# A change to a kernel

A Trainium2 kernel in raw Bass. Each change is traced through the code before it is run; then its result is given, and at the end why.

## The inputs

From the reference program:

~~~python
D_MODEL = 1024
BATCH = 1
SEQ = 256
DEPTH = 2
HEAD_DIM = 64
N_HEADS_A = 8
N_HEADS_B = 8
D_ATTN = (N_HEADS_A + N_HEADS_B) * HEAD_DIM
D_ATTN_IN = 3 * D_ATTN + N_HEADS_B
MOBA_BLOCK = 256
MOBA_TOPK = 3
MOBA_QCHUNK = 32
FOX_QBLOCK = 128
REL_BUCKETS = 32
REL_MAX_DIST = 128
SGU_CHUNK = 128
SGU_GROUPS = 8
SGU_WIDTH = D_MODEL
D_FF = 2816
PLE_DIM = 256
N_EVEN = (DEPTH + 1) // 2
N_ODD = DEPTH // 2
DN_ALPHA = (2.0 * DEPTH) ** 0.25
DN_BETA = (8.0 * DEPTH) ** -0.25
LN_EPS = 1e-5
NEG_INF = -1e30
kernel_name = "hybrid_moba_fox_gmlp_macaron_deepnorm"
_drawn_inputs = setup_inputs
def setup_inputs(seed: int = 0) -> dict:
    key = jax.random.key(seed)
    ks = jax.random.split(key, 20)
    D = D_MODEL
    def nrm(k, shape, s):
        return jax.random.normal(k, shape, jnp.float32) * s
    return {
        "x": nrm(ks[0], (BATCH, SEQ, D), 1.0),
        "p": nrm(ks[1], (DEPTH, BATCH, SEQ, PLE_DIM), 1.0),
        "ln_g": 1.0 + nrm(ks[2], (DEPTH, 3, D), 0.02),
        "ln_b": nrm(ks[3], (DEPTH, 3, D), 0.02),
        "ffn_w_gate": nrm(ks[4], (DEPTH, 2, D, D_FF), D ** -0.5),
        "ffn_w_up": nrm(ks[5], (DEPTH, 2, D, D_FF), D ** -0.5),
        "ffn_w_down": nrm(ks[6], (DEPTH, 2, D_FF, D), DN_BETA * D_FF ** -0.5),
        "attn_w_in": nrm(ks[7], (N_EVEN, D, D_ATTN_IN), D ** -0.5),
        "attn_b_f": jax.random.uniform(ks[8], (N_EVEN, N_HEADS_B), jnp.float32, 2.0, 6.0),
        "attn_w_out": nrm(ks[9], (N_EVEN, D_ATTN, D), DN_BETA * D_ATTN ** -0.5),
        "rel_bias": nrm(ks[10], (REL_BUCKETS, N_HEADS_A), 0.5),
        "sgu_w_in": nrm(ks[11], (N_ODD, D, 2 * SGU_WIDTH), D ** -0.5),
        "sgu_b_in": nrm(ks[12], (N_ODD, 2 * SGU_WIDTH), 0.02),
        "sgu_ln_g": 1.0 + nrm(ks[13], (N_ODD, SGU_WIDTH), 0.02),
        "sgu_ln_b": nrm(ks[14], (N_ODD, SGU_WIDTH), 0.02),
        "sgu_w_s": nrm(ks[15], (N_ODD, SGU_GROUPS, SGU_CHUNK, SGU_CHUNK), SGU_CHUNK ** -0.5),
        "sgu_b_s": 1.0 + nrm(ks[16], (N_ODD, SGU_GROUPS, SGU_CHUNK), 0.1),
        "sgu_w_out": nrm(ks[17], (N_ODD, SGU_WIDTH, D), DN_BETA * SGU_WIDTH ** -0.5),
        "ple_w_proj": nrm(ks[18], (DEPTH, PLE_DIM, D), PLE_DIM ** -0.5),
        "ple_w_gate": nrm(ks[19], (DEPTH, D, D), D ** -0.5),
    }
def setup_inputs(seed=0):
    import zlib
    import numpy as np
    out = dict(_drawn_inputs(seed))
    spreads = {}
    factors = {'rel_bias': 3.184, 'sgu_b_in': 8.0, 'sgu_ln_g': 8.0, 'sgu_ln_b': 8.0, 'sgu_b_s': 2.843}
    for name, (base, spread) in spreads.items():
        noise = np.random.default_rng([zlib.crc32(name.encode()), seed]).standard_normal(out[name].shape)
        drawn = base * np.exp(spread * noise) if base else spread * noise
        out[name] = __import__('jax').numpy.asarray(drawn.astype(out[name].dtype))
    for name, factor in factors.items():
        out[name] = (out[name] * factor).astype(out[name].dtype)
    return out
~~~

## The kernel

This version passes the check below. Parts that the changes do not touch are left out, as marked.

~~~python
import math
from contextlib import ExitStack
import numpy as np
import concourse.bass as bass
from concourse import mybir
F32 = mybir.dt.float32
F32R = mybir.dt.float32r
ALU = mybir.AluOpType
ACT = mybir.ActivationFunctionType
AXX = mybir.AxisListType.X
P = 128
D = 1024
S = 256
HALVES = S // P
KB = D // P
FF = 2816
FC = 256
NCH = FF // FC
HD = 64
HEADS = 8
PLE = 256
DEPTH = 2
ALPHA = (2.0 * DEPTH) ** 0.25
EPS = 1e-5
WARM = 7
NEG = -1e30
SCALE = HD ** -0.5
BUCKETS = 32
PHASES = [("ffn", 0, 0), ("attn", 0, 1), ("ffn", 0, 2), ("ple", 0, 0),
          ("ffn", 1, 0), ("sgu", 1, 1), ("ffn", 1, 2), ("ple", 1, 0)]
SGU_ORDER = [2, 3, 0, 1]
PAIR = [(0, 0), (1, 0), (0, 1), (1, 1)]
ATTN_ORDER = [
    ("g", 0, 0), ("half1",), ("flip",), ("g", 0, 1), ("turn", 0, 0), ("forget",),
    ("g", 1, 0), ("turn", 0, 1), ("exp",), ("g", 1, 1), ("turn", 1, 0), ("log",),
    ("g", 2, 0), ("pT", 0), ("turn", 1, 1), ("g", 2, 1), ("cT",),
    ("g", 3, 0), ("pT", 1), ("head", 0), ("g", 3, 1), ("turn", 3, 0), ("head", 1), ("head", 2),
    ("g", 4, 0), ("turn", 3, 1), ("head", 3), ("head", 4),
    ("g", 4, 1), ("turn", 4, 0), ("head", 5), ("head", 6),
    ("g front", 5, 0), ("turn", 4, 1), ("head", 7), ("g back", 5, 0), ("head", 8),
    ("g front", 5, 1), ("head", 9), ("g back", 5, 1), ("head", 10),
] + [("head", n) for n in range(HEADS + 3, 2 * HEADS + 1)] + [
    ("out front", 0, 0, 4), ("head", 2 * HEADS + 1),
    ("out front", 1, 0, 2), ("oT", 0), ("out front", 1, 2, 4), ("oT", 1)]
PROJ_AT = HEADS + 3
# ... lines 46 to 60 left out
        for key, bank in banks:
# ... lines 62 to 64 left out
P_PHASE = 6
def p_use(k, c, h):
    return 1 if k == P_PHASE and c >= 2 - h else 0
def phase_bases():
    per = {"ffn": dict(g=NCH, d=NCH, u=NCH, t=NCH + 2, v=NCH + 2, a=2 * NCH, x=4, r=4, ln=1),
           "attn": dict(g=9, d=0, u=6, t=6 + HEADS + 1 + 2, v=4, a=0, x=8, r=4, ln=1),
           "sgu": dict(g=6, d=0, u=4, t=2 + 2, v=4, a=8, x=8, r=4, ln=2),
           "ple": dict(g=2, d=1, u=2, t=2, v=2, a=4, x=4, r=0, ln=0)}
# ... lines 73 to 83 left out
def build(nc, bucket_onehot, x_in, p_in, ln_g, ln_b, w_gate, w_up, w_down, attn_w_in, attn_b_f, attn_w_out,
# ... lines 85 to 91 left out
    def g_used(m):
        return 2 * m + 3 if isinstance(m, int) and m in pair_firsts else 2 * m + 2
    bias_rows = nc.dram_tensor("bias_rows", (HEADS, 512), F32, kind="Internal").ap()
    with ExitStack() as ctx:
        def sb(name, shape, dt=F32, where=ctx):
            return where.enter_context(nc.sbuf_tensor(name, shape, dt))
        def sem(name):
            return ctx.enter_context(nc.semaphore(name))
# ... lines 100 to 139 left out
            d_hi = sb("d_hi", [P, 2, 2, D], F32R, region)
            d_lo = sb("d_lo", [P, 2, 2, D], F32R, region)
        with ExitStack() as region:
            qT = sb("qT", [P, HEADS, S], where=region)
            kT = sb("kT", [P, HEADS, S], where=region)
            v_att = sb("v_att", [P, HALVES, 2 * 512], where=region)
            head_c = sb("head_c", [HEADS, 2048], where=region)
        bias_rev = v_att
        proj0 = bias_tab[:, :].rearrange("p (h j n) -> p h j n", h=2, j=2)
        with ExitStack() as region:
            u_sgu = sb("u_sgu", [P, HALVES, D], where=region)
            v_sgu = sb("v_sgu", [P, HALVES, D], where=region)
            ws_tok = sb("ws_tok", [P, HEADS, P], where=region)
            ws_T = sb("ws_T", [P, HEADS, P], where=region)
        region_end = sb("region_tail", [P, 2, 2 * D + 2 * D])
        del region_end
        causal = sb("causal", [P, S])
        causal_c = sb("causal_c", [P, 2, 384])
        rel_sb = sb("rel_sb", [BUCKETS, HEADS])
        onehot_sb = probs[0:BUCKETS, :, :].rearrange("p a b -> p (a b)")[:, 0:512]
        bias_row_sb = logits[0:HEADS, :, :].rearrange("p a b -> p (a b)")[:, 0:512]
        c_hi = sb("c_hi", [HEADS, S + P], F32R)
        c_lo = sb("c_lo", [HEADS, S + P], F32R)
        sel_r = sb("sel_r", [HEADS, HEADS * P], F32R)
        lf = head_c[:, :].rearrange("p (n s) -> p n s", s=S)
        acc = [ctx.enter_context(nc.psum_tensor(f"acc{h}", [P, 2, 512], F32)) for h in range(2)]
        gu = [ctx.enter_context(nc.psum_tensor(f"gu{h}", [P, 512], F32)) for h in range(2)]
        tp = [ctx.enter_context(nc.psum_tensor(f"tp{h}", [P, 512], F32)) for h in range(2)]
        heads_out = [[acc[1][:, 0, :], acc[1][:, 1, :]], [gu[0][:, :], gu[1][:, :]]]
        raw_a, raw_b, raw_d = sem("raw_a"), sem("raw_b"), sem("raw_d")
        high_a, high_b, high_d = sem("high_a"), sem("high_b"), sem("high_d")
        raw_q = [sem("raw_q0"), sem("raw_q1"), sem("raw_q2"), sem("raw_q3")]
        high_q, split_q = sem("high_q"), sem("split_q")
        split_a, split_b, split_d = sem("split_a"), sem("split_b"), sem("split_d")
        g_done = sem("g_done")
        d_first = sem("d_first")
        d_done = sem("d_done")
        gu_taken = [sem("gu_taken0"), sem("gu_taken1")]
        tp_full = [sem("tp_full0"), sem("tp_full1")]
        tp_hi = [sem("tp_hi0"), sem("tp_hi1")]
        tp_taken = [sem("tp_taken0"), sem("tp_taken1")]
        act_done = sem("act_done")
        tok_ready = sem("tok_ready")
        acc_read = sem("acc_read")
        x_loaded, p_loaded = [sem("x_loaded0"), sem("x_loaded1")], sem("p_loaded")
        ln_loaded = sem("ln_loaded")
        var_ready, rstd_ready = sem("var_ready"), sem("rstd_ready")
        step = sem("step")
        const_ready, pool_step = sem("const_ready"), sem("pool_step")
        bias_in, bias_mm, bias_sb, bias_st, bias_ld, bias_flip, bias_done = (
            sem("bias_in"), sem("bias_mm"), sem("bias_sb"), sem("bias_st"), sem("bias_ld"), sem("bias_flip"),
# ... lines 191 to 194 left out
        s_full, s_taken, p_ready, pv_done = sem("s_full"), sem("s_taken"), sem("p_ready"), sem("pv_done")
# ... lines 196 to 226 left out
        def _(sp):
            def load_half(n, k, c, part):
                raw, loaded, split = ((rawA, raw_a, split_a), (rawB, raw_b, split_b))[part]
                if isinstance(n, int) and n == 1:
                    sp.wait_ge(split_q, 2 * part + 2)
                else:
                    sp.wait_ge(split, n - 1)
                for b, cols, src in g_source(k, c, part):
                    sp.dma_start(raw[:, b, cols], src).then_inc(loaded, 16)
            def load_d(m, src):
                if not (isinstance(m, int) and m == 0):
                    sp.wait_ge(split_d, m)
                sp.dma_start(rawD[:, :, :], src).then_inc(raw_d, 16)
            def load_x(h):
                sp.dma_start(x_tok[:, h, :], x_in[0, h * P:(h + 1) * P, :]).then_inc(x_loaded[h], 16)
            load_x(0)
            for quarter in range(4):
# ... lines 244 to 246 left out
                for b, cols, src in g_source(0, 0, part):
                    sp.dma_start((rawA, rawB)[part][:, ks, cols], src[:, ks]).then_inc(raw_q[quarter], 16)
            for k, (kind, i, s) in enumerate(PHASES):
                g0, d0 = bases[k]["g"], bases[k]["d"]
                chunks = {"ffn": NCH, "attn": 9, "sgu": 6, "ple": 2}[kind]
                def load_next(c, part):
                    if c + 1 < chunks:
                        load_half(g0 + c + 1, k, c + 1, part)
                    elif k + 1 < len(PHASES):
                        load_half(g0 + c + 1, k + 1, 0, part)
# ... lines 257 to 284 left out
        def _(pe):
            def product(dst, hi, lo, w_hi, w_lo, first=True, last=True):
                for b in range(len(hi)):
                    pe.matmul(dst, hi[b], w_hi[b], start=first and b == 0, stop=False)
                    pe.matmul(dst, hi[b], w_lo[b], start=False, stop=False)
                    done = pe.matmul(dst, lo[b], w_hi[b], start=False, stop=last and b == len(hi) - 1)
                return done
            def g_piece(slot, h, dst, k_from, k_to):
                tok = slice(h * P, (h + 1) * P)
                ks = range(k_from, k_to)
                return product(dst, [xT_hi[:, b, tok] for b in ks], [xT_lo[:, b, tok] for b in ks],
                               [g_hi[:, slot, b, :] for b in ks], [g_lo[:, slot, b, :] for b in ks],
                               first=k_from == 0, last=k_to == KB)
            def g_product(n, slot, h, dst, operand_wait=None, between=None, parts=(0, 1)):
                for part in parts:
                    if operand_wait is not None:
                        operand_wait(part, h)
                    if h == 0:
                        pe.wait_ge((split_a, split_b)[part], n)
                    done = g_piece(slot, h, dst, 4 * part, 4 * part + 4)
                    if part == 0 and between is not None:
                        between()
                done.then_inc(g_done, 1)
            def g_first(dst, turn_1):
                for quarter in range(4):
                    pe.wait_ge(split_q, quarter + 1)
                    if quarter == 3:
                        turn_1()
                    done = g_piece(0, 0, dst, 2 * quarter, 2 * quarter + 2)
                done.then_inc(g_done, 1)
            def bank_free(bank, uses):
                if not (isinstance(uses, int) and uses == 0):
                    pe.wait_ge(gu_taken[bank], uses)
            def d_product(m, slot, h, hi, lo, first, last, js=(0, 1)):
                pe.wait_ge(split_d, m + 1)
                for j in js:
                    cols = slice(512 * j, 512 * j + 512)
                    done = product(acc[h][:, j, :], [hi[:, b, :] for b in range(2)],
                                   [lo[:, b, :] for b in range(2)],
                                   [d_hi[:, slot, b, cols] for b in range(2)],
                                   [d_lo[:, slot, b, cols] for b in range(2)], first=first, last=last)
                    if j == 0 and last:
                        done.then_inc(d_first, 1)
                if 1 in js:
                    done.then_inc(d_done, 1)
            def transposes(bank, use, srcs):
                if not (isinstance(use, int) and use == 0):
                    pe.wait_ge(tp_taken[bank], use)
                for q, src in enumerate(srcs):
                    rows = src.shape[0]
                    done = pe.transpose(tp[bank][0:src.shape[1], rows * q:rows * q + rows], src,
                                        ident[0:rows, 0:rows])
                done.then_inc(tp_full[bank], 1)
            def token_transposes(src, h, use, needs):
                for j in range(2):
                    pe.wait_ge(*needs[j])
                    transposes(j, use, [src[:, h, 512 * j + P * q:512 * j + P * q + P] for q in range(4)])
            def xT_block_wait(use):
                return lambda j, h: pe.wait_ge(tp_taken[j], use[h] + 1)
            def ln_turn_block(h, j, x0, use):
                pe.wait_ge(tok_ready, x0 + 2 * h + j + 1)
                transposes(j, use[h], [x_tok[:, h, 512 * j + P * q:512 * j + P * q + P] for q in range(4)])
            def ln_turn(h, x0, use):
                for j in range(2):
                    ln_turn_block(h, j, x0, use)
            def g_product_turning(n, slot, h, dst, operand_wait, turn_block):
                for part, ks in ((0, 4), (1, KB - 1)):
                    operand_wait(part, h)
                    if h == 0:
                        pe.wait_ge((split_a, split_b)[part], n)
                    g_piece(slot, h, dst, 4 * part, ks)
                turn_block(0)
                g_piece(slot, h, dst, KB - 1, KB).then_inc(g_done, 1)
                turn_block(1)
            pe.wait_ge(const_ready, 1)
            use = (0, 1)
            token_transposes(x_tok, 0, 0, [(x_loaded[0], 16)] * 2)
            for _ in range(WARM):
                pe.matmul(acc[0][:, 0, 0:P], ident[:, :], ident[:, :], start=True, stop=True)
            def half1():
                token_transposes(x_tok, 1, 1, [(x_loaded[1], 16)] * 2)
            half1_block = None
            for k, (kind, i, s) in enumerate(PHASES):
                B = bases[k]
                g0, d0, u0, t0, x0, a0 = (B[q] for q in ("g", "d", "u", "t", "x", "a"))
                x_wait = xT_block_wait(use)
                if kind == "ffn":
                    def up(c, cs, h, between=None, operand_wait=None):
                        bank_free(h, u0 + c)
                        g_product(g0 + c, (g0 + cs) % 2, h, gu[h][:, :], operand_wait, between)
                    def turn(c, cs, h):
                        pe.wait_ge(gu_taken[h], u0 + c + 1)
                        transposes(h, t0 + c + p_use(k, cs, h), [stage[:, h, FC + P * b:FC + P * b + P] for b in range(2)])
                    def down(c, cs, h, js=(0, 1)):
                        pe.wait_ge(tp_taken[h], t0 + c + (2 if k == P_PHASE and cs >= 1 else 1))
                        if k == 0 and cs == 0 and h == 1:
                            pe.wait_ge(bias_sb, 1)
                        at = 2 if h == 1 and cs == NCH - 1 else h
                        d_product(d0 + c, (d0 + cs) % 2, h, hT_hi[:, at], hT_lo[:, at], first=cs == 0,
                                  last=cs == NCH - 1, js=js)
                    def chunk(c, cs):
                        up(c, cs, 0)
                        turn(c - 1, cs - 1, 1)
                        down(c - 1, cs - 1, 0)
                        up(c, cs, 1)
                        turn(c, cs, 0)
                        down(c - 1, cs - 1, 1)
# ... lines 392 to 401 left out
                    if k == 0:
                        pe.wait_ge(bias_in, 32)
                        pe.matmul(acc[1][0:HEADS, 1, :], rel_sb[:, :], onehot_sb, start=True,
                                  stop=True).then_inc(bias_mm, 1)
                    turn(0, 0, 0)
                    chunk(1, 1)
# ... lines 408 to 429 left out
                    def half1(x0=x0, use=use):
                        ln_turn(1, x0, use)
                    def half1_block(j, x0=x0, use=use):
                        ln_turn_block(1, j, x0, use)
                if kind == "ple":
                    for n, (j, h) in enumerate(PAIR):
                        if n < 2:
                            bank_free(j, u0)
# ... lines 438 to 454 left out
                        if n == 1 and i == 1:
                            half1()
                            d_product(d0, d0 % 2, 0, pT_hi[:, 0], pT_lo[:, 0], first=True, last=True)
                        if n == 2 and i == 1:
                            d_product(d0, d0 % 2, 1, pT_hi[:, 1], pT_lo[:, 1], first=True, last=True)
                    use = (t0, t0 + 1)
                    def half1(x0=x0, use=use):
                        ln_turn(1, x0, use)
                if kind == "attn":
                    def scores(n):
                        g, hh, sl = n // HEADS, n % HEADS, n % 2
                        rows, blk = slice(HD * (hh % 2), HD * (hh % 2) + HD), 4 * g + hh // 2
                        if n == 0:
                            pe.wait_ge(f_arg, 1)
                        if hh == 0:
                            for b in range(2):
                                pe.wait_ge(tp_taken[b], t0 + tp_of[("turn", 3 * g + 1, b)][1] + 1)
                        if n >= 2:
                            pe.wait_ge(s_taken, n - 1)
                        if n == HEADS:
                            pe.wait_ge(const_ready, 4)
                        if g == 1:
                            for start, c_part in ((True, c_hi), (False, c_lo)):
                                pe.matmul(acc[0][:, sl, 0:S + P], sel_r[:, hh * P:hh * P + P], c_part[:, :],
                                          start=start, stop=False)
                        for i_q, cols in ((1, slice(0, S)), (0, slice(S, S + P))):
                            done = pe.matmul(acc[0][:, sl, cols], qT[rows, blk, i_q * P:i_q * P + P],
                                             kT[rows, blk, 0:cols.stop - cols.start], start=g == 0,
                                             stop=g == 0 or i_q == 0)
                        done.then_inc(s_full, 1)
                    def probs_turn(n):
                        pe.wait_ge(p_ready, n + 1)
                        bank, at = tp_of[("probs", n)]
                        transposes(bank, t0 + at, [probs[:, bank, P * q:P * q + P] for q in range(3)])
                    def values(n):
                        g, hh, sl = n // HEADS, n % HEADS, n % 2
                        pe.wait_ge(tp_taken[sl], t0 + tp_of[("probs", n)][1] + 1)
                        if hh == 0:
                            for h in range(HALVES):
                                pe.wait_ge(gu_taken[h], u0 + 3 * (g + 1))
                        vc = slice(g * 512 + hh * HD, g * 512 + hh * HD + HD)
                        oc = slice(hh * HD, hh * HD + HD)
                        o = heads_out[g]
                        pe.matmul(o[0][:, oc], probsT[:, sl, 2 * P:3 * P], v_att[:, 0, vc],
                                  start=True, stop=True)
                        pe.matmul(o[1][:, oc], probsT[:, sl, 0:P], v_att[:, 0, vc], start=True, stop=False)
                        pe.matmul(o[1][:, oc], probsT[:, sl, P:2 * P], v_att[:, 1, vc],
                                  start=False, stop=True).then_inc(pv_done, 1)
                    def proj(q):
                        h, j = q // 2, q % 2
# ... lines 505 to 511 left out
                        slot = (g0 + 6) % 2
                        done = product(acc[1][:, j, :], [pT_hi[:, h, b, :] for b in range(2)],
                                       [pT_lo[:, h, b, :] for b in range(2)],
                                       [g_hi[:, slot, 4 * b + j, :] for b in range(2)],
# ... lines 516 to 592 left out
                    def y_wait(j, h):
                        bank, at = tp_of[("oT", h)]
                        pe.wait_ge(tp_taken[bank], t0 + at + 1)
                if kind == "sgu":
                    def mix(h):
                        pe.wait_ge(vn_ready, 2 * (h + 1))
                        for g in range(HEADS):
                            done = pe.matmul(acc[h][:, g // 4, P * (g % 4):P * (g % 4) + P], ws_T[:, g, :],
                                             v_sgu[:, h, P * g:P * g + P], start=True, stop=True)
                        done.then_inc(mix_done, 1)
                    def y_turn(h):
                        token_transposes(t_tok, h, t0 + h, [(tok_ready, x0 + 2 * h + j + 1) for j in range(2)])
# ... lines 605 to 623 left out
                    def y_wait(j, h, use=use):
                        pe.wait_ge(tp_taken[j], use[h] + 1)
                if kind in ("attn", "sgu"):
                    for n, (j, h) in enumerate(PAIR):
                        def x_turn(x0=x0 + 4, after=after):
                            ln_turn(0, x0, after)
# ... lines 630 to 640 left out
                    def half1_block(j, x0=x0 + 4, use=use):
                        ln_turn_block(1, j, x0, use)
        @block.scalar
        def _(act):
            def copy(dst, src, scale=1.0):
                return act.activation(dst, src, ACT.Copy, scale=scale)
            def hi_g(n, part):
                raw, loaded, done = ((rawA, raw_a, high_a), (rawB, raw_b, high_b))[part]
                hi_g_into(n, n % 2, part)
            def hi_g_into(n, slot, part):
                raw, loaded, done = ((rawA, raw_a, high_a), (rawB, raw_b, high_b))[part]
                act.wait_ge(loaded, 32 * n)
                if not (isinstance(n, int) and n < 2):
                    act.wait_ge(g_done, g_used(n - 2))
                copy(g_hi[:, slot, 4 * part:4 * part + 4, :], raw[:, :, :]).then_inc(done, 1)
            def hi_d(m, slot, free=None):
                act.wait_ge(raw_d, 16 * m + 16)
                if not (isinstance(m, int) and m < 2):
                    act.wait_ge(d_done, 2 * m - 2 if free is None else free)
                copy(d_hi[:, slot, :, :], rawD[:, :, :]).then_inc(high_d, 1)
            def xT_high(h, use):
                for j in range(2):
                    xT_high_block(j, h, use + h, bank=j)
            def xT_high_block(j, h, use, bank):
                act.wait_ge(tp_full[bank], use + 1)
                copy(xT_hi[:, 4 * j:4 * j + 4, h * P:(h + 1) * P],
                     tp[bank][:, :].rearrange("p (b t) -> p b t", b=4)).then_inc(tp_hi[bank], 1)
            def hT_high(h, use, at=None):
                act.wait_ge(tp_full[h], use + 1)
                copy(hT_hi[:, h if at is None else at, :, :], tp[h][:, 0:2 * P].rearrange("p (b t) -> p b t", b=2)).then_inc(tp_hi[h], 1)
# ... lines 671 to 675 left out
            def half1():
                xT_high(1, 0)
            for k, (kind, i, s) in enumerate(PHASES):
                B = bases[k]
# ... lines 680 to 682 left out
                    def gate(c, h, value=None):
                        act.wait_ge(g_done, 2 * c + (2 * g0 + h + 1))
                        act.activation(stage[:, h, 0:FC], gu[h][:, 0:FC], ACT.Silu).then_inc(act_done, 1)
# ... lines 686 to 728 left out
                    def half1(use=use):
                        xT_high(1, use)
# ... lines 731 to 749 left out
                    def half1(use=t0):
                        xT_high(1, use)
                if kind == "attn":
                    def hi_rows(n, part, rows):
                        raw = (rawA, rawB)[part]
                        act.wait_ge((raw_a, raw_b)[part], 32 * n)
                        act.wait_ge(g_done, g_used(n - 2))
                        return copy(g_hi[:, n % 2, 4 * part + rows.start:4 * part + rows.stop, :], raw[:, rows, :])
                    for e in ATTN_ORDER:
                        if e[0] in ("g", "g back"):
                            c, h = e[1:]
                            if c == 5:
                                hi_rows(g0 + 6, h, slice(0, 2)).then_inc((high_a, high_b)[h], 1)
                            else:
                                hi_g(g0 + c + 1, h)
# ... lines 765 to 781 left out
                        elif e[0] == "exp":
                            act.wait_ge(f_arg, 1)
                            act.activation(lf[:, 3, :], lf[:, 2, :], ACT.Exp).then_inc(f_exp, 1)
                        elif e[0] == "log":
                            act.wait_ge(f_arg, 2)
                            act.activation(lf[:, 5, :], lf[:, 4, :], ACT.Ln).then_inc(f_ln, 1)
                        elif e[0] == "head":
                            n = e[1]
# ... lines 790 to 803 left out
                            if PROJ_AT < n <= PROJ_AT + 4:
# ... lines 805 to 807 left out
                                else:
                                    act.wait_ge(g_done, 2 * (g0 + 6) + q // 2 + 1)
                                copy(proj0[:, q // 2, q % 2, :], acc[1][:, q % 2, :]).then_inc(proj_taken, 1)
                            if PROJ_AT <= n < PROJ_AT + 4:
                                part, rows = (n - PROJ_AT) // 2, (n - PROJ_AT) % 2
                                done = hi_rows(g0 + 7, part, slice(2 * rows, 2 * rows + 2))
                                done.then_inc((out_high_front, (high_a, high_b)[part])[rows], 1)
                            if n in (15, 16):
                                h = n - 15
                                act.wait_ge(o_turned, h + 1)
                                copy(xT_hi[:, 0:4, h * P:(h + 1) * P],
                                     acc[1][:, h, :].rearrange("p (b t) -> p b t", b=4)).then_inc(o_hi, 1)
                        elif e[0] == "oT":
                            h = e[1]
# ... lines 822 to 826 left out
                    def hi_after():
                        act.wait_ge(raw_a, 32 * (g0 + 9))
                        act.wait_ge(out_front_done, 1)
                        copy(g_hi[:, (g0 + 9) % 2, 0:4, :], rawA[:, :, :]).then_inc(high_a, 1)
                        xT_high(0, end)
                        hi_g(g0 + 9, 1)
                if kind == "sgu":
                    def gelu(n, dst, cols):
                        act.wait_ge(gu_taken[n % 2], u0 + n // 2 + 1)
                        act.activation(dst[:, cols[0], 512 * cols[1]:512 * cols[1] + 512], stage[:, n % 2, :],
                                       ACT.Gelu_apprx_tanh).then_inc(act_done, 1)
# ... lines 838 to 863 left out
                    def hi_after():
                        hi_g(g0 + 6, 0)
                        xT_high(0, end)
                        hi_g(g0 + 6, 1)
                if kind in ("attn", "sgu"):
                    hi_after()
                    def half1(use=end):
                        xT_high(1, use)
        @block.vector
        def _(dve):
            steps = [0]
            def link(instruction):
                instruction.then_inc(step, 1)
                steps[0] += 1
                dve.wait_ge(step, steps[0])
            def low(dst, src, hi):
                return dve.tensor_tensor(dst, src, hi.bitcast(F32), ALU.subtract)
            def lo_g_into(n, slot, part):
                raw, high, done = ((rawA, high_a, split_a), (rawB, high_b, split_b))[part]
                ks = slice(4 * part, 4 * part + 4)
                dve.wait_ge(high, n)
                low(g_lo[:, slot, ks, :], raw[:, :, :], g_hi[:, slot, ks, :]).then_inc(done, 1)
            def lo_g(n, part):
                lo_g_into(n, n % 2, part)
            def lo_d(m, slot):
                dve.wait_ge(high_d, m + 1)
                low(d_lo[:, slot, :, :], rawD[:, :, :], d_hi[:, slot, :, :]).then_inc(split_d, 1)
            def xT_low(h, use):
                for j in range(2):
                    xT_low_block(j, h, use + h, bank=j)
            def xT_low_block(j, h, use, bank):
                dve.wait_ge(tp_hi[bank], use + 1)
                part = (slice(None), slice(4 * j, 4 * j + 4), slice(h * P, (h + 1) * P))
                low(xT_lo[part], tp[bank][:, :].rearrange("p (b t) -> p b t", b=4), xT_hi[part])\
                    .then_inc(tp_taken[bank], 1)
            def hT_low(h, use, at=None):
                at = h if at is None else at
                dve.wait_ge(tp_hi[h], use + 1)
                low(hT_lo[:, at, :, :], tp[h][:, 0:2 * P].rearrange("p (b t) -> p b t", b=2), hT_hi[:, at, :, :])\
                    .then_inc(tp_taken[h], 1)
            def ln_moments(h, done):
                link(done)
                link(dve.bn_aggr(mean_var[:, h, :], stats[:, h, :]))
                dve.tensor_scalar(var_eps[:, h:h + 1], mean_var[:, h, 1:2], EPS, None, ALU.add)\
                    .then_inc(var_ready, 1)
            def ln_stats(src, h):
                for j in range(2):
                    done = dve.bn_stats(stats[:, h, 6 * j:6 * j + 6], src[:, 512 * j:512 * j + 512])
                ln_moments(h, done)
            def ln_apply_row(src, dst, h, ln, ready):
                if h == 0:
                    dve.wait_ge(ln_loaded, 32 * (ln + 1))
# ... lines 916 to 921 left out
                for j, cols in enumerate(blocks):
                    dve.wait_ge(step, steps[0] - 1 + j)
                    dve.scalar_tensor_tensor(out=dst[:, cols], in0=src[:, cols], scalar=rstd[:, h:h + 1],
                                             in1=beta[:, cols], op0=ALU.mult, op1=ALU.add).then_inc(ready, 1)
            def ln_apply(src, dst, h, ln, j, ready):
                if j == 0 and h == 0:
                    dve.wait_ge(ln_loaded, 32 * (ln + 1))
                cols = slice(512 * j, 512 * j + 512)
                link(dve.scalar_tensor_tensor(out=src[:, cols], in0=src[:, cols], scalar=mean_var[:, h, 0:1],
                                              in1=gamma[:, cols], op0=ALU.subtract, op1=ALU.mult))
                if j == 0:
                    dve.wait_ge(rstd_ready, 2 * ln + h + 1)
                dve.scalar_tensor_tensor(out=dst[:, cols], in0=src[:, cols], scalar=rstd[:, h:h + 1],
                                         in1=beta[:, cols], op0=ALU.mult, op1=ALU.add).then_inc(ready, 1)
            def residual(h, j, r0, done):
                dve.wait_ge(*done)
                cols = slice(512 * j, 512 * j + 512)
                dve.scalar_tensor_tensor(out=t_tok[:, h, cols], in0=x_tok[:, h, cols], scalar=ALPHA,
                                         in1=acc[h][:, j, :], op0=ALU.mult, op1=ALU.add).then_inc(acc_read, 1)
                dve.wait_ge(acc_read, r0 + 2 * h + j + 1)
                return dve.bn_stats(stats[:, h, 6 * j:6 * j + 6], t_tok[:, h, cols])
            def x_apply(h, ln, j):
                ln_apply(t_tok[:, h, :], x_tok[:, h, :], h, ln, j, tok_ready)
            def norm_half1(r0, ln, done, use):
                def apply():
                    ln_apply_row(t_tok[:, 1, :], x_tok[:, 1, :], 1, ln, tok_ready)
                return lambda: ln_moments(1, residual(1, 1, r0, done)), apply, lambda: xT_low(1, use)
# ... lines 949 to 956 left out
            def half1():
                for part in half1_steps:
                    part()
            for k, (kind, i, s) in enumerate(PHASES):
                B = bases[k]
# ... lines 962 to 964 left out
                if kind == "ffn":
                    def gated(c, h):
                        dve.wait_ge(act_done, 2 * c + (a0 + h + 1))
                        dve.scalar_tensor_tensor(out=stage[:, h, FC:2 * FC], in0=stage[:, h, 0:FC], scalar=0.5,
                                                 in1=gu[h][:, FC:2 * FC], op0=ALU.mult, op1=ALU.mult)\
                            .then_inc(gu_taken[h], 1)
# ... lines 971 to 1020 left out
                    if k == 0:
                        dve.wait_ge(f_hi, 1)
                        low(wf_lo[:, :, :], wf_raw[:, :, :], wf_hi[:, :, :]).then_inc(f_split, 1)
                    light = False
                    half1_steps = norm_half1(r0, ln0, (d_done, 2 * (d0 + NCH)), use)
# ... lines 1026 to 1054 left out
                if kind == "attn":
                    def group_out(g, halves=(0, 1)):
                        cols = slice(HEADS * g, HEADS * g + HEADS)
                        if 0 in halves:
                            dve.wait_ge(pv_done, HEADS * (g + 1))
                            link(dve.reciprocal(row_inv[:, :, cols], row_sum[:, :, cols]))
                        for q in halves:
                            dve.tensor_tensor(
                                t_tok[:, q, 512 * g:512 * g + 512].rearrange("p (n d) -> p n d", d=HD),
                                heads_out[g][q].rearrange("p (n d) -> p n d", d=HD),
                                row_inv[:, q, cols].unsqueeze(2).to_broadcast([P, HEADS, HD]),
                                ALU.mult).then_inc(tok_ready, 1)
                    half1()
                    for e in ATTN_ORDER:
# ... lines 1069 to 1077 left out
                        elif e[0] == "pT":
                            h = e[1]
                            dve.wait_ge(tp_hi[h], v0 + 1)
                            low(pT_lo[:, h, :, :], tp[h][:, 0:2 * P].rearrange("p (b t) -> p b t", b=2),
                                pT_hi[:, h, :, :]).then_inc(tp_taken[h], 1)
                        elif e[0] == "turn":
# ... lines 1084 to 1088 left out
                        elif e[0] == "forget":
                            dve.wait_ge(rows_loaded, 32)
                            dve.wait_ge(f_mm, 1)
                            link(dve.tensor_scalar(lf[:, 6, :], acc[0][0:HEADS, 0, 0:S], bf_col, None, ALU.add))
                            link(dve.tensor_scalar(lf[:, 7, :], lf[:, 6, :], -1.0, None, ALU.mult))
                            dve.tensor_tensor(lf[:, 2, :], lf[:, 6, :], lf[:, 7, :], ALU.min).then_inc(f_arg, 1)
                        elif e[0] == "flip":
                            dve.wait_ge(bias_flip, 1)
                            for q in range(4):
                                done = dve.tensor_copy(bias_tab[:, 512 * q:512 * q + 512],
                                                       acc[q // 2][:, q % 2, :])
                            done.then_inc(bias_done, 1)
                        elif e[0] == "exp":
                            dve.wait_ge(f_exp, 1)
                            link(dve.tensor_scalar(lf[:, 4, :], lf[:, 3, :], 1.0, None, ALU.add))
                            dve.tensor_scalar(lf[:, 7, :], lf[:, 4, :], -1.0, None, ALU.add).then_inc(f_arg, 1)
                            link(dve.reciprocal(lf[:, 0, :], lf[:, 4, :]))
                            dve.wait_ge(f_arg, 2)
                            link(dve.tensor_tensor(lf[:, 7, :], lf[:, 3, :], lf[:, 7, :], ALU.subtract))
                            link(dve.tensor_tensor(lf[:, 7, :], lf[:, 7, :], lf[:, 0, :], ALU.mult))
                            link(dve.memset(lf[:, 2, :], 1.0))
                        elif e[0] == "log":
                            dve.wait_ge(f_ln, 1)
                            link(dve.tensor_tensor(lf[:, 5, :], lf[:, 5, :], lf[:, 7, :], ALU.add))
                            link(dve.tensor_scalar(lf[:, 7, :], lf[:, 6, :], 0.0, None, ALU.min))
                            link(dve.tensor_tensor(lf[:, 7, :], lf[:, 7, :], lf[:, 5, :], ALU.subtract))
                            link(dve.tensor_tensor_scan(lf[:, 0, :], lf[:, 2, :], lf[:, 7, :], 0.0,
                                                        ALU.mult, ALU.add))
                            link(dve.tensor_scalar(lf[:, 1, :], lf[:, 0, :], -1.0, None, ALU.mult))
                            keys = ((slice(0, S), slice(0, S)), (slice(S, S + P), slice(0, P)))
                            for cols, src in keys:
                                done = dve.tensor_copy(c_hi[:, cols], lf[:, 1, src])
                            link(done)
                            for cols, src in keys:
                                done = low(c_lo[:, cols], lf[:, 1, src], c_hi[:, cols])
                            done.then_inc(f_cum, 1)
                        elif e[0] == "cT":
                            for h in range(HALVES):
                                dve.wait_ge(tp_full[h], t0 + tp_of[("cT", h)][1] + 1)
                                dve.tensor_copy(c_tok[:, h, :], tp[h][:, 0:HEADS]).then_inc(tp_taken[h], 1)
                        elif e[0] == "head":
                            n = e[1]
                            if n < 2 * HEADS:
                                g, hh, b = n // HEADS, n % HEADS, n % 2
                                pieces = ((0, slice(0, S), 0), (1, slice(S, S + P), P))
                                if n == 0:
                                    dve.wait_ge(bias_done, 1)
                                if n == HEADS:
                                    for h in range(HALVES):
                                        dve.wait_ge(tp_taken[h], t0 + tp_of[("cT", h)][1] + 1)
                                if g == 1:
                                    for q, cols, at in pieces:
                                        done = dve.tensor_scalar(causal_c[:, b, cols], causal[:, at:S],
                                                                 c_tok[:, 1 - q, hh:hh + 1], None, ALU.add)
                                    link(done)
                                dve.wait_ge(s_full, n + 1)
                                if n >= 2:
                                    dve.wait_ge(p_ready, n - 1)
                                for q, cols, at in pieces:
                                    add = (causal_c[:, b, cols] if g == 1
                                           else bias_tab[:, S * hh + at:S * hh + S])
                                    done = dve.tensor_tensor_reduce(
                                        out=logits[:, b, cols], in0=acc[0][:, b, cols], in1=add, scale=1.0,
                                        scalar=-3.0e38, op0=ALU.add, op1=ALU.max,
                                        accum_out=row_max[:, b, q:q + 1])
# ... lines 1154 to 1185 left out
                    def biased(n, c):
                        at = 512 * SGU_ORDER[c]
                        dve.wait_ge(g_done, 2 * g0 + n + 1)
                        if n >= 2:
                            dve.wait_ge(act_done, a0 + n - 1)
                        dve.tensor_tensor(stage[:, n % 2, :], gu[n % 2][:, :], bias_tab[:, at:at + 512], ALU.add)\
                            .then_inc(gu_taken[n % 2], 1)
                    def gate_y(h):
                        dve.wait_ge(mix_done, h + 1)
                        dve.wait_ge(act_done, a0 + 7 + h)
                        for g in range(HEADS):
                            cols = slice(P * g, P * g + P)
                            done = dve.scalar_tensor_tensor(
                                out=t_tok[:, h, cols], in0=acc[h][:, g // 4, P * (g % 4):P * (g % 4) + P],
                                scalar=bs_col[:, g:g + 1], in1=u_sgu[:, h, cols], op0=ALU.add, op1=ALU.mult)
                            if g % 4 == 3:
                                done.then_inc(tok_ready, 1)
# ... lines 1203 to 1234 left out
                if kind in ("attn", "sgu"):
# ... lines 1236 to 1244 left out
                    lo_g(out0 + 2, 1)
                    light = False
                    half1_steps = norm_half1(r0, ln0, (g_done, 2 * out0 + 4), end)
        @block.gpsimd
        def _(pool):
            pool.memset(ident[:, :], 0.0).then_inc(pool_step, 1)
            pool.wait_ge(pool_step, 1)
            pool.affine_select(out=ident[:, :], in_=ident[:, :], compare_op=ALU.not_equal, fill=1.0, base=0,
                               pattern=[[-1, P]], channel_multiplier=1).then_inc(const_ready, 1)
            pool.memset(flip[:, :], 0.0).then_inc(pool_step, 1)
            pool.wait_ge(pool_step, 2)
            pool.affine_select(out=flip[:, :], in_=flip[:, :], compare_op=ALU.not_equal, fill=1.0, base=1 - P,
                               pattern=[[1, P]], channel_multiplier=1).then_inc(const_ready, 1)
            pool.dma_start(rel_sb[:, :], rel_bias).then_inc(bias_in, 16)
            pool.dma_start(onehot_sb, bucket_onehot).then_inc(bias_in, 16)
            pool.memset(neg_half, -0.5).then_inc(pool_step, 1)
            def load_ln(ln):
                g, b = [(ln_g[i, s], ln_b[i, s]) for i, s in ((0, 0), (0, 1), (0, 2), (1, 0))][ln] if ln < 4 \
                    else ((sgu_ln_g[0], sgu_ln_b[0]), (ln_g[1, 1], ln_b[1, 1]), (ln_g[1, 2], ln_b[1, 2]))[ln - 4]
                for dst, src in ((gamma, g), (beta, b)):
                    pool.dma_start(dst[:, :], src.partition_broadcast(P)).then_inc(ln_loaded, 16)
            pool.wait_ge(split_a, 1)
            load_ln(0)
            with nc.allow_non_contiguous_dma(reason="eight columns, once"):
                pool.dma_start(wf_raw[:, :, :], attn_w_in[0].rearrange("(b p) n -> p b n", p=P)
                               [:, :, 6 * 512:6 * 512 + HEADS]).then_inc(f_loaded, 16)
                pool.dma_start(bs_col, sgu_b_s[0].rearrange("g t -> t g")).then_inc(rows_loaded, 16)
            pool.dma_start(bf_col, attn_b_f.rearrange("o n -> n o")).then_inc(rows_loaded, 16)
            pool.dma_start(p_tok[:, :, :], p_in[0, 0].rearrange("(h p) n -> p h n", p=P)).then_inc(p_loaded, 16)
            pool.memset(causal[:, :], 0.0).then_inc(pool_step, 1)
            pool.memset(sel_r[:, :].bitcast(F32), 0.0).then_inc(pool_step, 1)
            pool.wait_ge(pool_step, 5)
            pool.affine_select(out=causal[:, :], in_=causal[:, :], compare_op=ALU.is_ge, fill=NEG, base=P,
                               pattern=[[-1, S]], channel_multiplier=1).then_inc(const_ready, 1)
            sel_v = sel_r[:, :].rearrange("p (n t) -> p n t", t=P)
            pool.affine_select(out=sel_v, in_=sel_v.bitcast(F32), compare_op=ALU.not_equal, fill=1.0, base=0,
                               pattern=[[-1, HEADS], [0, P]], channel_multiplier=1).then_inc(const_ready, 1)
            pool.wait_ge(bias_sb, 1)
            pool.dma_start(bias_rows, bias_row_sb).then_inc(bias_st, 16)
            pool.wait_ge(bias_st, 16)
            ln_end = []
            for k, (kind, _, _) in enumerate(PHASES):
                if kind == "ffn":
                    ln_end.append((tok_ready, bases[k]["x"] + 4))
                elif kind == "sgu":
                    ln_end.append((vn_ready, 4))
                if kind in ("attn", "sgu"):
                    ln_end.append((tok_ready, bases[k]["x"] + 8))
            for ln in range(total["ln"]):
                for h in range(HALVES):
                    pool.wait_ge(var_ready, 2 * ln + h + 1)
                    pool.tensor_tensor(rstd[:, h:h + 1], var_eps[:, h:h + 1], neg_half, ALU.pow)\
                        .then_inc(rstd_ready, 1)
                    if ln == 3 and h == 0:
                        pool.wait_ge(d_done, 2 * (bases[4]["d"] + NCH))
                        pool.dma_start(ws_tok[:, :, :], sgu_w_s[0].rearrange("g t s -> t g s")).then_inc(ws_raw, 16)
                    if ln == 0 and h == 0:
                        pool.wait_ge(d_done, 2 * NCH)
# ... lines 1303 to 1305 left out
                if ln == 3:
                    pool.wait_ge(ws_raw, 16)
                    pool.affine_select(out=ws_tok[:, :, :], in_=ws_tok[:, :, :], compare_op=ALU.is_ge, fill=0.0,
                                       base=0, pattern=[[0, HEADS], [-1, P]], channel_multiplier=1)\
                        .then_inc(ws_loaded, 1)
                    pool.dma_start(p_tok[:, :, :], p_in[1, 0].rearrange("(h p) n -> p h n", p=P))\
# ... lines 1312 to 1318 left out
def bucket_of(n):
    exact = BUCKETS // 2
    if n < exact:
        return n
    big = exact + int(np.float32(np.log(np.float32(n / exact))) / np.float32(math.log(128 / exact))
                      * np.float32(BUCKETS - exact))
    return min(big, BUCKETS - 1)
_INS = ["x", "p", "ln_g", "ln_b", "ffn_w_gate", "ffn_w_up", "ffn_w_down", "attn_w_in", "attn_b_f", "attn_w_out",
        "rel_bias", "sgu_w_in", "sgu_b_in", "sgu_ln_g", "sgu_ln_b", "sgu_w_s", "sgu_b_s", "sgu_w_out",
        "ple_w_proj", "ple_w_gate"]
def kernel(**inputs):
# ... lines 1330 to 1336 left out
    args = [nc.dram_tensor("in_bucket_onehot", onehot.shape, F32, kind="ExternalInput").ap()]
    for name in _INS:
        a = np.ascontiguousarray(inputs[name])
        arrays[f"in_{name}"] = a
        args.append(nc.dram_tensor(f"in_{name}", a.shape, mybir.dt.from_np(a.dtype), kind="ExternalInput").ap())
    out = nc.dram_tensor("out_0", (1, S, D), F32, kind="ExternalOutput").ap()
# ... lines 1343 to 1346 left out
~~~

## The check

Each version is built for the chip and then run in the instruction-level simulator with its race detector on. The run must end, and the outputs must be finite and agree with the reference within bounds. A version can fail by a data race, a semaphore race, a deadlock, NaN or inf, wrong values, a read of memory that it has not written, or a refusal by the build. The simulator fills memory that was never written with NaN and refuses most reads of bytes that still belong to an earlier tile.

## Change 1, to the kernel above

~~~diff
--- before.py
+++ after.py
@@ -19,6 +19,7 @@
 HD = 64
 HEADS = 8
 PLE = 256
+LO_ROW = 32
 DEPTH = 2
 ALPHA = (2.0 * DEPTH) ** 0.25
 EPS = 1e-5
@@ -158,9 +159,9 @@
         rel_sb = sb("rel_sb", [BUCKETS, HEADS])
         onehot_sb = probs[0:BUCKETS, :, :].rearrange("p a b -> p (a b)")[:, 0:512]
         bias_row_sb = logits[0:HEADS, :, :].rearrange("p a b -> p (a b)")[:, 0:512]
-        c_hi = sb("c_hi", [HEADS, S + P], F32R)
-        c_lo = sb("c_lo", [HEADS, S + P], F32R)
-        sel_r = sb("sel_r", [HEADS, HEADS * P], F32R)
+        c_pair = sb("c_pair", [LO_ROW + HEADS, S + P], F32R)
+        c_hi, c_lo = c_pair[0:HEADS, :], c_pair[LO_ROW:LO_ROW + HEADS, :]
+        sel_r = sb("sel_r", [LO_ROW + HEADS, HEADS * P], F32R)
         lf = head_c[:, :].rearrange("p (n s) -> p n s", s=S)
         acc = [ctx.enter_context(nc.psum_tensor(f"acc{h}", [P, 2, 512], F32)) for h in range(2)]
         gu = [ctx.enter_context(nc.psum_tensor(f"gu{h}", [P, 512], F32)) for h in range(2)]
@@ -474,9 +475,8 @@
                         if n == HEADS:
                             pe.wait_ge(const_ready, 4)
                         if g == 1:
-                            for start, c_part in ((True, c_hi), (False, c_lo)):
-                                pe.matmul(acc[0][:, sl, 0:S + P], sel_r[:, hh * P:hh * P + P], c_part[:, :],
-                                          start=start, stop=False)
+                            pe.matmul(acc[0][:, sl, 0:S + P], sel_r[:, hh * P:hh * P + P], c_pair[:, :],
+                                      start=True, stop=False)
                         for i_q, cols in ((1, slice(0, S)), (0, slice(S, S + P))):
                             done = pe.matmul(acc[0][:, sl, cols], qT[rows, blk, i_q * P:i_q * P + P],
                                              kT[rows, blk, 0:cols.stop - cols.start], start=g == 0,
@@ -1116,6 +1116,7 @@
                                                         ALU.mult, ALU.add))
                             link(dve.tensor_scalar(lf[:, 1, :], lf[:, 0, :], -1.0, None, ALU.mult))
                             keys = ((slice(0, S), slice(0, S)), (slice(S, S + P), slice(0, P)))
+                            dve.wait_ge(const_ready, 4)
                             for cols, src in keys:
                                 done = dve.tensor_copy(c_hi[:, cols], lf[:, 1, src])
                             link(done)
@@ -1273,11 +1274,15 @@
             pool.dma_start(p_tok[:, :, :], p_in[0, 0].rearrange("(h p) n -> p h n", p=P)).then_inc(p_loaded, 16)
             pool.memset(causal[:, :], 0.0).then_inc(pool_step, 1)
             pool.memset(sel_r[:, :].bitcast(F32), 0.0).then_inc(pool_step, 1)
-            pool.wait_ge(pool_step, 5)
+            pool.memset(c_pair[:, :].bitcast(F32), 0.0).then_inc(pool_step, 1)
+            pool.wait_ge(pool_step, 6)
             pool.affine_select(out=causal[:, :], in_=causal[:, :], compare_op=ALU.is_ge, fill=NEG, base=P,
                                pattern=[[-1, S]], channel_multiplier=1).then_inc(const_ready, 1)
             sel_v = sel_r[:, :].rearrange("p (n t) -> p n t", t=P)
             pool.affine_select(out=sel_v, in_=sel_v.bitcast(F32), compare_op=ALU.not_equal, fill=1.0, base=0,
+                               pattern=[[-1, HEADS], [0, P]], channel_multiplier=1).then_inc(pool_step, 1)
+            pool.wait_ge(pool_step, 7)
+            pool.affine_select(out=sel_v, in_=sel_v.bitcast(F32), compare_op=ALU.not_equal, fill=1.0, base=-LO_ROW,
                                pattern=[[-1, HEADS], [0, P]], channel_multiplier=1).then_inc(const_ready, 1)
             pool.wait_ge(bias_sb, 1)
             pool.dma_start(bias_rows, bias_row_sb).then_inc(bias_st, 16)
~~~

### Trace

1. Hunks in order.
   - Constant: `LO_ROW = 32` is added.
   - SBUF: `c_hi` and `c_lo`, each [8, 384] F32R, become slices 0:8 and 32:40 of `c_pair` [40, 384]. `sel_r` grows from 8 to 40 partitions.
   - PE, `scores`: two matmuls with K=8 into `acc[0][:, sl, 0:384]` become one with K=40 over `sel_r` and `c_pair`.
   - DVE, "log": `dve.wait_ge(const_ready, 4)` is added before the `c_hi` copies.
   - Pool: a memset of `c_pair` is added, the wait on `pool_step` goes from 5 to 6, the first `sel_v` select now increments `pool_step`, and a wait for 7 and a second select with `base=-LO_ROW` follow. The second select increments `const_ready`.

2. Space and shape. Per partition, `c_hi` and `c_lo` took 2 × 384 × 4 = 3072 bytes, and `c_pair` takes 1536. `sel_r` keeps 8 × 128 × 4 = 4096 bytes in the free dimension, and only its partition count grows. The total falls by 1536 bytes, so no space fault arises. `c_pair` is declared outside the shared regions, so nothing printed aliases it.

3. Does the selector hold the right ones? Both selects walk p in 0..39, n in 0..7 and t in 0..127, with value base + p − n. Base 0 gives zero at p = n, so rows 0..7 get 1.0 in block n. For p = 8 or p = 39 and n = 7 the value is 1 or 32, so the zeros stay. Base −32 gives zero at p = 32 + n: p = 32 with n = 0, p = 35 with n = 3, p = 39 with n = 7. At p = 0 the value is −32 or less, so `in_` is kept and the first diagonal survives. Block hh thus has ones at rows hh and 32 + hh and zeros elsewhere.

4. Pool counts. The increments of `pool_step` are `ident` 1, `flip` 2, `neg_half` 3, `causal` 4, `sel_r` 5, `c_pair` 6. The wait for 6 needs all of them, so both memsets of selector operands have landed before the selects. The first `sel_v` select raises it to 7. The second reads and writes the same bytes in place, and `pool.wait_ge(pool_step, 7)` orders them. The Trainium skill's GPSIMD page warns that consecutive Pool instructions are no barrier between cores; here waits stand wherever bytes are shared. The `causal` select touches other bytes.

5. `const_ready`. The values are `ident` 1, `flip` 2, `causal` 3 and now the second selector select 4. A wait for 4 needs all four increments, since only four are printed. PE's `pe.wait_ge(const_ready, 4)` at n == HEADS therefore still stands behind the finished selector, including both diagonals.

6. Could the memset of `c_pair` wipe data DVE wrote, or race with it? The memset increments `pool_step` to 6, Pool waits for 6, and the later selects issue after that, the last one raising `const_ready` to 4. DVE runs `dve.wait_ge(const_ready, 4)` before the first `dve.tensor_copy(c_hi[:, cols], ...)`. The chain memset, wait, select, DVE write is complete, and the `c_lo` writes follow the same wait.

7. Can the new DVE wait hang? Before reaching value 4, Pool waits only for its own `pool_step` and for `pool.wait_ge(split_a, 1)`. DVE meets `split_a` at the start of the first FFN, long before "log" in phase 1. `pool.wait_ge(bias_sb, 1)` stands after the last select. No edge leads from DVE's "log" step back to those Pool instructions, so no cycle forms. The wait does not change `steps[0]`, so the `link` counts are intact.

8. Who writes each byte PE now reads? `c_pair` rows 0..7 come from the two copies: columns 0:256 and 256:384. Rows 32..39 come from the two `low` calls over the same columns. Rows 8..31 hold only the memset's zeros. Every one of the 40 × 384 elements is finite and written, and 0 × 0 adds nothing, so uninitialised NaN cannot enter through the gap.

9. Does PE wait for the DVE writes? The final `low` increments `f_cum`, as before. The place where PE waits for it is in the omitted attention lines; the diff alters neither it nor the increment. `link(done)` still separates the hi copies from the low subtraction, and the second copy completes behind the first on DVE's FIFO.

10. Is `low` legal with output on partition 32 and inputs on partition 0? `lf[:, 1, src]` and `c_hi[:, cols]` both start in quadrant 0, so the two-input quadrant rule is met. The output has 8 partitions from start 32, inside quadrant 1. The Trainium skill's Vector engine model treats the output's start quadrant separately from the inputs', and the hang predicate concerns two SBUF inputs in different quadrants. `hi.bitcast(F32)` still acts on a slice. The move of rows is intended: source partition h goes to 32 + h.

11. Is the PE product right? `sel_r[:, hh*P:hh*P+P]` is [40, 128] and `c_pair[:, :]` is [40, 384]. Both start at partition 0 and the output has 384 fp32 columns, 1536 bytes, within one 2048-byte bank. For n = 8 (hh 0, sl 0) it gives hi[0] + lo[0] on all 128 rows. For n = 11, hh 3, sl 1 it picks rows 3 and 35. For n = 15, hh 7, it picks rows 7 and 39. The F32R operands are the same hi and lo values as before, so the sum is the same up to fp32 accumulation order.

12. Accumulation flags. `start=True` clears the bank's `has_written` bits and writes columns 0:384. The two score matmuls use `start=g == 0`, which is False here, and cover 0:256 and 256:384, each adding to set bits. The dropped matmul had neither start nor stop nor an increment, so `s_full` still gains one per head and no wait was lost.

13. PE row tiles. For odd hh the score operands lie in rows 64:128, while the selector product occupies rows 0:40, in the same PSUM bank. The Trainium skill says writes from different row tiles of one tiling mode into one bank and quadrant can collide. Is a tile mode set here? The printed calls name no tile position, and the old K=8 product likewise sat in low rows ahead of a product in rows 64:128. A 40-row operand might be given a 64-row tile, matching the score's mode; nothing printed decides that. This remains a real but unproved risk.

14. F32R typing. `pool.memset(c_pair[:, :].bitcast(F32), 0.0)` follows the form of the `sel_r` memset, but rows 8..31 are never rewritten under F32R, whereas `sel_r` is rewritten entirely. Zero is exact in either format, so values are unaffected. The Trainium skill does not say whether a build check objects, so a small chance of refusal remains.

15. Weighing. Space, counts, diagonals, initial bytes and accumulation close. The riskiest new access is DVE's write of `c_hi` over bytes Pool has just zeroed, and `dve.wait_ge(const_ready, 4)` closes it. What stays open are the row-tile pairing of step 13 and the typing of step 14, neither shown to fail. The forecast is a pass.

Verdict before the run: it passes the check (chance of passing: 73 in 100).

### Result

The version failed with a data race.

~~~text
PsumBankConflict: PSUM bank conflict (core 0): PE WRITE(acc0) and the earlier PE WRITE(acc0) both use PSUM bank 1, partitions 0-31, and nothing orders them: the earlier instruction is PE instruction #1283 and engine PE is only synchronized with PE instructions through #1246. PSUM collision: two Tensor Engine matmuls from different row tiles (stationary operands at SBUF partitions 0 and 64, tiling mode 64x128) write the same PSUM bank quadrant (partitions 0-127 and 0-127) without ordering. The PE array runs different row tiles of one tiling mode concurrently; on trn2 this is NRT error 1004 (PSUM_COLLISION) at 4 or more fp32 columns per matmul and silently wrong sums at 1-2 columns.
Prior Instruction I-1405 :  PE Matmult wait:S[s_taken]>=8 out=[dt.float32@acc0_set+512:[[1024, 128], [1, 384]]] in=[dt.float32r@c_pair_set:[[384, 40], [1, 384]], dt.float32r@sel_r_set+128:[[1024, 40], [1, 128]]] start_tensor_calc=True stop_tensor_calc=False tile_size=(64, 128) tile_position=(0, 0) 
Current Instruction I-1406 :  PE Matmult out=[dt.float32@acc0_set+512:[[1024, 128], [1, 256]]] in=[dt.float32@kT_set+132096:[[2048, 64], [1, 256]], dt.float32@qT_set+132224:[[2048, 64], [1, 128]]] start_tensor_calc=False stop_tensor_calc=False tile_size=(64, 128) tile_position=(64, 0) 
~~~

## Trying a fix

Step 13 found it: `s_taken` >= 8 and `sel_r_set+128` mark n = 9, hh = 1. The 40-row `c_pair` product has tile_size (64, 128) at row 0; the `kT`/`qT` product has that mode at row 64. A selector of more than 64 rows leaves that mode.

~~~diff
--- before.py
+++ after.py
@@ -20,5 +20,5 @@
 HEADS = 8
 PLE = 256
-LO_ROW = 32
+LO_ROW = 64
 DEPTH = 2
 ALPHA = (2.0 * DEPTH) ** 0.25
~~~

With K = 72 the selector product should take the full 128-row mode, so it no longer pairs with the score's row tile at 64 in one mode. `c_lo` starts at partition 64, a quadrant boundary; the second diagonal moves to rows 64 to 71, and the memset zeros rows 8 to 63. Bytes per partition and semaphore counts stay. The remaining risk is a conflict rule between different modes, though the earlier K=8 product before 64-row scores passed. Chance of passing: 90 in 100.

The patched version passed the check.

The check confirms that the patched version passes with the one changed constant; it was not run on a chip. It prints no tile for the 72-row product, so the full 128-row mode is inferred from the row count. The patch cures the fault and keeps the single merged matmul, with no wait added. It gives up the 64-row tile: the selector product now needs both row halves of the array. The other printed uses follow `LO_ROW`.

## Why change 1 failed

By the Trainium skill's PSUM page, two TensorE writes from different row tiles of one tiling mode into one bank and quadrant need software ordering. Before the change the selector had K = 8, which likely got a 32-row tile and so another mode than the score's; no message prints it. At hh = 0 both products start at partition 0. On trn2 the skill measured error 1004 at 4 or more fp32 columns, and these writes have 384 and 256.

The trace in hindsight. Step 13 reached the spot and then let it go: "nothing printed decides that". It set beside the risk that "the old K=8 product likewise sat in low rows", without working out that 8 rows fit a 32-row strip and 40 do not, so the old placement was no precedent. The score operand has exactly 64 rows, starting at 64 for odd hh, and the skill names 32 and 64 as array tile sizes. A 64-row tile for both products was the leading reading, and no wait is printed between them.

Step 12 closed accumulation on flags alone, without the order of the writes. Step 15 then ranked a well-ordered DVE write as the riskiest access above this one.

Step 14's doubt is answered for this check: the patched version keeps `pool.memset(c_pair[:, :].bitcast(F32), 0.0)` with gap rows, now 8 to 63, written only by it, and passes. The counts in steps 2 to 5 and the selector rows in step 11 hold for the failing version.

To carry over. When a change alters the contraction depth or start partition of a matmul that writes a PSUM bank which other matmuls write, work out each one's row tile from its depth and start partition, for every loop index that moves an operand. Writes from two different row tiles of one tiling mode into one bank and quadrant need ordering, separate banks or quadrants, a shared row tile, or another tiling mode for one of them, as its depth gave in the patch that passed here.
